# A change to a kernel

A Trainium2 kernel in Tile. Each change is traced through the code before it is run; then its result is given, and at the end why.

## The inputs

From the reference program:

~~~python
D_MODEL = 1024
BATCH = 1
SEQ = 256
DEPTH = 2
EPS = 1e-6
HEAD_DIM = 64
ATTN_Q_HEADS = 8
ATTN_KV_HEADS = 2
ATTN_GROUP = ATTN_Q_HEADS // ATTN_KV_HEADS
ATTN_WIDTH = ATTN_Q_HEADS * HEAD_DIM
KV_WIDTH = ATTN_KV_HEADS * HEAD_DIM
WINDOW = 128
ATTN_BLOCK = WINDOW
ROPE_THETA = 10000.0
SSM_HEADS = 8
SSM_HEAD_DIM = 64
SSM_WIDTH = SSM_HEADS * SSM_HEAD_DIM
SSM_GROUPS = 2
SSM_HEADS_PER_GROUP = SSM_HEADS // SSM_GROUPS
SSM_STATE = 128
CONV_WIDTH = 4
CONV_CH = SSM_WIDTH + 2 * SSM_GROUPS * SSM_STATE
CHUNK = 128
MIX_WIDTH = ATTN_WIDTH + SSM_WIDTH
IN_WIDTH = ATTN_WIDTH + 2 * KV_WIDTH + SSM_WIDTH + CONV_CH + SSM_HEADS
IN_SPLITS = [ATTN_WIDTH,
             ATTN_WIDTH + KV_WIDTH,
             ATTN_WIDTH + 2 * KV_WIDTH,
             ATTN_WIDTH + 2 * KV_WIDTH + SSM_WIDTH,
             ATTN_WIDTH + 2 * KV_WIDTH + SSM_WIDTH + CONV_CH]
FFN_DIM = 2816
N_EXPERTS = 8
TOP_K = 2
EXPERT_DIM = 3584
MOE_BLOCK = 256
N_DENSE = (DEPTH + 1) // 2
~~~

The reference program's inputs, by name, type and shape:

~~~text
x: float32 [1, 256, 1024]
c: float32 [1, 1024]
positions: int32 [1, 256]
ada_w: float32 [2, 1024, 6144]
ada_b: float32 [2, 6144]
norm_mix_g: float32 [2, 1024]
norm_ffn_g: float32 [2, 1024]
w_in: float32 [2, 1024, 2312]
w_out: float32 [2, 1024, 1024]
attn_sinks: float32 [2, 8]
conv_w: float32 [2, 4, 1024]
conv_b: float32 [2, 1024]
dt_bias: float32 [2, 8]
a_log: float32 [2, 8]
d_skip: float32 [2, 8]
ssm_norm_g: float32 [2, 512]
ffn_w_gate: float32 [1, 1024, 2816]
ffn_w_up: float32 [1, 1024, 2816]
ffn_w_down: float32 [1, 2816, 1024]
router_w: float32 [1, 1024, 8]
moe_w_gate: float32 [1, 8, 1024, 3584]
moe_w_up: float32 [1, 8, 1024, 3584]
moe_w_down: float32 [1, 8, 3584, 1024]
final_norm_g: float32 [1024]
~~~

## The kernel

This version passes the check below. Parts that the changes do not touch are left out, as marked.

~~~python
import numpy as np
from contextlib import ExitStack
import concourse.bass as bass
import concourse.tile as tile
from concourse import mybir
F32 = mybir.dt.float32
F32R = mybir.dt.float32r
I32 = mybir.dt.int32
U32 = mybir.dt.uint32
AF = mybir.ActivationFunctionType
OP = mybir.AluOpType
AX = mybir.AxisListType
P = 128
D = 1024
KT = D // P
T = 256
DEPTH = 2
EPS = 1e-6
IN_W = 2312
FFN = 2816
NE = 8
ED = 3584
CAP = P
NEG = -1.0e30
RAW = 2080
RAW_BUFS = 8
SPLIT_BUFS = 5
LOOK = 4
TWO_PI = [6.28125, 0.0019340515136718750, 1.25590001e-06, 1.15e-12]
def two_pi_parts():
    left = 2.0 * np.pi
    parts = []
    for bits in (9, 11, 11):
        e = np.floor(np.log2(left))
        q = 2.0 ** (e - bits + 1)
        v = np.floor(left / q) * q
        parts.append(float(v))
        left -= v
    parts.append(float(np.float32(left)))
    return parts
class Weight:
    def __init__(self, parts, nk, width):
        self.parts, self.half, self.width = parts, nk // 2, width
    def _at(self, which, k):
        t = self.parts[k // self.half][which]
        o = (k % self.half) * self.width
        return t[:, o:o + self.width]
    def hi(self, k, a=0, b=None):
        return self._at(0, k)[:, a:b]
    def lo(self, k, a=0, b=None):
        return self._at(1, k)[:, a:b]
class Stream:
    def __init__(self, nc, raw_pool, split_pool, units):
        self.nc, self.raw_pool, self.split_pool, self.units = nc, raw_pool, split_pool, units
        self.loaded = 0
        self.consumed = 0
        self.done = [False] * len(units)
        self.tiles = {}
        self.parts = {}
# ... lines 60 to 65 left out
    def pump(self):
        while self.consumed < len(self.units) and self.done[self.consumed]:
            self.consumed += 1
        while self.loaded < len(self.units) and self.loaded < self.consumed + RAW_BUFS:
            u = self.units[self.loaded]
            t = self.raw_pool.tile([P, RAW], F32, name="raw")
# ... lines 72 to 79 left out
    def _split(self):
        if self.split_unit is None:
            j = self.split_to
            while j < len(self.units) and self.units[j]["kind"] != "w":
                j += 1
            if j >= self.loaded:
                return False
            self.split_unit, self.split_half = j, 0
            self.parts[j] = []
# ... lines 89 to 92 left out
        hi = self.split_pool.tile([P, RAW // 2], F32R, name="hi")
        lo = self.split_pool.tile([P, RAW // 2], F32R, name="lo")
        nc.scalar.activation(hi[:, :h], t[:, a:a + h], AF.Copy)
        nc.vector.tensor_tensor(lo[:, :h], t[:, a:a + h], hi[:, :h].bitcast(F32), op=OP.subtract)
        self.parts[j].append((hi, lo))
        self.split_half += 1
        self.split_count += 1
# ... lines 100 to 103 left out
    def prime(self, n=LOOK):
        while self.split_count < self.used_count + n and self._split():
            pass
    def take_cols(self, tag):
        parts = self.take(tag, 2).parts
        return [[[parts[n][i][:, k * 512:(k + 1) * 512] for i in range(2)] for k in range(2)] for n in range(2)]
    def take(self, tag, nk):
        j = self.next
        u = self.units[j]
        assert u["kind"] == "w" and u["tag"] == tag, (u["tag"], tag)
        self.next += 1
        while j not in self.parts or len(self.parts[j]) < 2:
            assert self._split()
        return Weight(self.parts.pop(j), nk, u["n"] // nk)
    def used(self):
        self.used_count += 1
        self.prime()
    def take_raw(self, tag):
        j = self.next
        u = self.units[j]
        assert u["kind"] == "raw" and u["tag"] == tag, (u["tag"], tag)
        self.next += 1
        return j, self.tiles[j]
    def release(self, j):
        self.done[j] = True
        self.pump()
def trunk(ctx, tc, x, c, positions, ada_w, ada_b, norm_mix_g, norm_ffn_g, w_in, w_out, attn_sinks,
          conv_w, conv_b, dt_bias, a_log, d_skip, ssm_norm_g, ffn_w_gate, ffn_w_up, ffn_w_down,
          router_w, moe_w_gate, moe_w_up, moe_w_down, final_norm_g, inv_freq, out, dbg=None):
    nc = tc.nc
    V, A, G, PE = nc.vector, nc.scalar, nc.gpsimd, nc.tensor
    const = ctx.enter_context(tc.tile_pool(name="const", bufs=1))
    raw_pool = ctx.enter_context(tc.tile_pool(name="raws", bufs=RAW_BUFS))
    split_pool = ctx.enter_context(tc.tile_pool(name="splits", bufs=SPLIT_BUFS))
    act = ctx.enter_context(tc.tile_pool(name="act", bufs=1))
    psum = ctx.enter_context(tc.tile_pool(name="psum", bufs=1, space=bass.MemoryType.PSUM))
    def ps(tag):
        return psum.tile([P, 512], F32, name="ps_" + tag, tag=tag, bufs={"w": 3, "m": 3, "d": 1, "a": 1}[tag])
    def bcast_rows(src, n, off=0):
        return bass.AP(tensor=src.tensor, offset=src.offset + off, ap=[[0, P], [1, n]])
    units = []
    def add_w(tag, loads, n):
        units.append(dict(kind="w", tag=tag, loads=loads, n=n))
    def add_cols(tag, w2d, c0, width):
        for kh in range(2):
            src = w2d[kh * 512:(kh + 1) * 512, c0:c0 + width].rearrange("(k p) f -> p k f", p=P)
            add_w(tag, [(0, 4 * width, src)], 4 * width)
    def add_rows(tag, w2d, r0, nrow):
        src = w2d[r0:r0 + nrow * P, :].rearrange("(k p) f -> p k f", p=P)
        add_w(tag, [(0, nrow * D, src)], nrow * D)
    def add_ada(l, g, k):
        units.append(dict(kind="raw", tag=("ada", l, g, k), n=2048,
                          loads=[(0, 2048, ada_w[l, k * P:(k + 1) * P, g * 2048:(g + 1) * 2048])]))
    WIN = [("bc", 1792, 520), ("x", 1280, 512), ("q", 0, 512), ("kv", 512, 256), ("z0", 768, 256), ("z1", 1024, 256)]
    def win_units(l):
        out_ = []
        for tag, c0, width in WIN:
            if width == 256:
                src = w_in[l, :, c0:c0 + width].rearrange("(k p) f -> p k f", p=P)
                out_.append(lambda s=src, t=tag: add_w((t, l), [(0, 8 * 256, s)], 8 * 256))
            else:
                for kh in range(2):
                    src = w_in[l, kh * 512:(kh + 1) * 512, c0:c0 + width].rearrange("(k p) f -> p k f", p=P)
                    out_.append(lambda s=src, t=tag, w=width: add_w((t, l), [(0, 4 * w, s)], 4 * w))
        return out_
    FCH = [(i * 512, min(512, FFN - i * 512)) for i in range((FFN + 511) // 512)]
    def ffn_units():
        out_ = []
        for ci, (c0, w) in enumerate(FCH):
            for half in range(0, w, 256):
                for wt, tag in ((ffn_w_gate[0], "g"), (ffn_w_up[0], "u")):
                    src = wt[:, c0 + half:c0 + half + 256].rearrange("(k p) f -> p k f", p=P)
                    out_.append(lambda s=src, t=tag: add_w((t, "ffn"), [(0, 2048, s)], 2048))
                src = ffn_w_down[0, c0 + half:c0 + half + 256, :].rearrange("(k p) f -> p k f", p=P)
                out_.append(lambda s=src: add_w(("d", "ffn"), [(0, 2048, s)], 2048))
        return out_
    def add_ada_half(l, part, k2):
        src = ada_w[l, k2 * 2 * P:(k2 + 1) * 2 * P, 4096 + part * D:4096 + (part + 1) * D].rearrange("(k p) f -> p k f", p=P)
        units.append(dict(kind="raw", tag=("adah", l, part, k2), n=2048, loads=[(0, 2048, src)]))
    WO_ORDER = (2, 3, 0, 1)
    def wo_units(l):
        for kp in WO_ORDER:
            add_rows(("wo", l), w_out[l], kp * 256, 2)
# ... lines 187 to 209 left out
    def add_down(e, ch):
        for hf in range(2):
            r0 = ch * 512 + hf * 256
            if (e, ch, hf) == (NE - 1, 6, 1):
                src = moe_w_down[0, e, r0:r0 + 256, :].rearrange("(k p) f -> p k f", p=P)
                add_w(("d", e), [(n * D, (n + 1) * D, src[:, :, n * 512:(n + 1) * 512]) for n in range(2)], 2048)
            else:
                add_rows(("d", e), moe_w_down[0, e], r0, 2)
    pend_d = None
    for e in range(NE):
        for ch in range(7):
            for wt, tag in ((moe_w_gate, "g"), (moe_w_up, "u")):
                add_cols((tag, e), wt[0, e], ch * 512, 512)
            if pend_d is not None:
                add_down(*pend_d)
            pend_d = (e, ch)
    add_down(*pend_d)
    S = Stream(nc, raw_pool, split_pool, units)
    xtok = act.tile([P, 2, D], F32, name="xtok", tag="A8")
    for b in range(2):
        nc.sync.dma_start(xtok[:, b, :], x[0, b * P:(b + 1) * P, :])
    rows1 = act.tile([P, P], F32, name="rows1", tag="sq", bufs=3)
    rows2 = act.tile([P, P], F32, name="rows2", tag="sq", bufs=3)
# ... lines 233 to 243 left out
    small = const.tile([P, 4, DEPTH * 8], F32)
# ... lines 245 to 247 left out
    pos_i = const.tile([P, 2], I32)
    nc.scalar.dma_start(pos_i, bass.AP(tensor=positions.tensor, offset=positions.offset, ap=[[1, P], [P, 2]]))
    ifr = const.tile([P, 32], F32)
    nc.scalar.dma_start(ifr, bcast_rows(inv_freq, 32))
    rw = const.tile([P, KT, NE], F32)
    nc.scalar.dma_start(rw, router_w[0].rearrange("(k p) e -> p k e", p=P))
    jp = const.tile([P, P], F32)
    G.iota(jp, pattern=[[1, P]], base=0, channel_multiplier=-1, allow_small_or_imprecise_dtypes=True)
    iota_t = const.tile([P, T], F32)
    G.iota(iota_t, pattern=[[1, T]], base=0, channel_multiplier=0, allow_small_or_imprecise_dtypes=True)
    ident = const.tile([P, P], F32)
    V.tensor_scalar(ident, jp, 0.0, None, op0=OP.is_equal)
    tri = const.tile([P, P], F32)
    V.tensor_scalar(tri, jp, 0.0, None, op0=OP.is_ge)
    before = const.tile([P, P], F32)
    V.tensor_scalar(before, jp, 0.0, None, op0=OP.is_gt)
    BF = mybir.dt.bfloat16
    amask2 = const.tile([P, 2, T], BF)
    amask4 = const.tile([P, 4, P], BF)
    dmask4 = const.tile([P, 4, P], BF)
    identb = const.tile([P, P], BF)
# ... lines 269 to 271 left out
    for i in range(4):
        V.tensor_scalar(amask4[:, i, :], jp, 0.0, NEG, op0=OP.is_gt, op1=OP.mult)
        V.tensor_scalar(dmask4[:, i, :], jp, 0.0, NEG, op0=OP.is_lt, op1=OP.mult)
    V.tensor_copy(identb, ident)
    ones = const.tile([P, P], F32)
    V.memset(ones, 1.0)
    sel4 = const.tile([P, 1], F32)
    V.memset(sel4, 1.0 / 32.0)
    tok1 = const.tile([P, 2], F32)
    G.iota(tok1, pattern=[[P, 2]], base=1, channel_multiplier=1, allow_small_or_imprecise_dtypes=True)
    vt = const.tile([P, P], F32)
    p = ps("w")
    PE.transpose(p[:, 0:P], rows1, ident)
    PE.transpose(p[:, P:P + 104], rows2[0:104, :], ident[0:104, 0:104])
    V.tensor_copy(vt, p[:, 0:P])
    adab = const.tile([P, 96], F32)
    V.tensor_copy(adab, p[:, P + 8:P + 104])
    aneg = const.tile([P, DEPTH * 8], F32)
    A.activation(aneg, alog_bc, AF.Exp)
    V.tensor_scalar(aneg, aneg, -1.0, None, op0=OP.mult)
    ct = const.tile([P, KT], F32)
    A.activation(ct, p[:, P:P + 8], AF.Silu)
    xT = const.tile([P, KT, T], F32)
    for b in range(2):
        for h in range(2):
            p = ps("w")
            for k in range(4):
                PE.transpose(p[:, k * P:(k + 1) * P], xtok[:, b, (4 * h + k) * P:(4 * h + k + 1) * P], ident)
            V.tensor_copy(xT[:, 4 * h:4 * h + 4, b * P:(b + 1) * P], p.rearrange("p (k t) -> p k t", k=4))
    cs2 = const.tile([P, 2, 2, 64], F32)
    posf = const.tile([P, 2], F32)
    V.tensor_copy(posf, pos_i)
    tp = two_pi_parts()
    ang = act.tile([P, 2, 32], F32, name="ang", tag="t1a")
    for b in range(2):
        V.tensor_scalar(ang[:, b, :], ifr, posf[:, b:b + 1], None, op0=OP.mult)
    for w_ in range(2):
        kk = act.tile([P, 2, 32], F32, name="kk", tag="t1b")
        quarter = 0.25 if w_ == 0 else 0.0
        MAGIC = 12582912.0
        V.tensor_scalar(kk, ang, 1.0 / (2.0 * np.pi), quarter, op0=OP.mult, op1=OP.add)
        V.tensor_scalar(kk, kk, MAGIC, -MAGIC, op0=OP.add, op1=OP.add)
        r = act.tile([P, 2, 32], F32, name="rr", tag="t1c")
# ... lines 315 to 320 left out
        if w_ == 0:
            A.activation(cs2[:, 0, :, 0:32], r, AF.Sin)
            V.tensor_copy(cs2[:, 0, :, 32:64], cs2[:, 0, :, 0:32])
        else:
            A.activation(cs2[:, 1, :, 32:64], r, AF.Sin)
            V.tensor_scalar(cs2[:, 1, :, 0:32], cs2[:, 1, :, 32:64], -1.0, None, op0=OP.mult)
    modT = [const.tile([P, 48], F32, name=f"modT{l}") for l in range(DEPTH)]
    ada_ps = {}
    def ada_step(l, g, k):
        j, t = S.take_raw(("ada", l, g, k))
        if k == 0:
            ada_ps[0] = ps("a")
        p = ada_ps[0]
        for i in range(4):
            PE.matmul(p[32 * i:32 * i + 32, :], ct[:, k:k + 1].to_broadcast([P, 32]), t[:, i * 512:(i + 1) * 512],
                      start=(k == 0), stop=(k == KT - 1))
        S.release(j)
        if k == KT - 1:
            ada_out(l, g, p)
    ada_acc = {}
    def ada_late(l, g, k):
        j, t = S.take_raw(("ada", l, g, k))
        if k == 0:
            ada_acc[g] = act.tile([P, 2048], F32, name="adacc", tag=("A8", "B8", "xbc")[g])
            V.tensor_scalar(ada_acc[g], t[:, 0:2048], ct[:, 0:1], None, op0=OP.mult)
        else:
            V.scalar_tensor_tensor(ada_acc[g], t[:, 0:2048], ct[:, k:k + 1], ada_acc[g], op0=OP.mult, op1=OP.add)
        S.release(j)
# ... lines 349 to 353 left out
    def ada_out(l, g, p):
        r = act.tile([P, 512], F32, name="adar", tag="adar")
        A.activation(r, p, AF.Copy)
        p2 = ps("a")
        for i in range(4):
            PE.transpose(p2[:, i * P:(i + 1) * P], r[:, i * P:(i + 1) * P], ident)
        pv = p2.rearrange("p (j c) -> p c j", j=4)[:, 0:P:32, :]
        V.tensor_tensor(modT[l][:, g * 16:(g + 1) * 16].rearrange("p (c j) -> p c j", c=4), pv,
                        adab[:, l * 48 + g * 16:l * 48 + (g + 1) * 16].rearrange("p (c j) -> p c j", c=4), op=OP.add)
    def ada_half(l, part, k2):
# ... lines 364 to 374 left out
        if k2 == 3:
            r = act.tile([P, 512], F32, name="adar", tag="adar")
# ... lines 377 to 385 left out
    def mod(l, i):
        return modT[l][:, i * 8:(i + 1) * 8]
    def rsqrt(ss, scale, n, tag):
        v = act.tile([P, 2 * n], F32, name="rs_v", tag="rs_v")
        vh = v[:, n:2 * n]
        ti = act.tile([P, n], I32, name="rs_i", tag="rs_i")
        y = act.tile([P, n], I32, name="rs_y" + tag, tag="rs_y" + tag)
        t = act.tile([P, n], F32, name="rs_t", tag="rs_t")
# ... lines 394 to 403 left out
    class Norm:
        def __init__(self):
            self.p = None
        def add(self, k):
            if self.p is None:
                self.p = ps("m")
            sq = act.tile([P, T], F32, name="sq", tag="sq", bufs=3)
            A.activation(sq, xT[:, k, :], AF.Square)
            i = k % 4
            PE.matmul(self.p[32 * i:32 * i + 32, 0:T], ones[:, 0:32], sq, start=(k < 4), stop=(k >= 4))
        def rstd(self):
            part = act.tile([P, T], F32, name="npart", tag="kT")
            A.activation(part, self.p[:, 0:T], AF.Copy)
            p2 = ps("m")
            for b in range(2):
                PE.matmul(p2[:, b:b + 1], part[:, b * P:(b + 1) * P], sel4, start=True, stop=True)
            return rsqrt(p2[:, 0:2], 1.0 / D, 2, "n")
        def rstd_bc(self):
            y = self.rstd()
            p3 = ps("m")
            for b in range(2):
                PE.matmul(p3[:, b * P:(b + 1) * P], y[:, b:b + 1].to_broadcast([P, P]), ident, start=True, stop=True)
            return p3[:, 0:T]
    def make_amp(l, which):
        amp = act.tile([P, KT], F32, name="amp", tag="amp", bufs=2)
        g = vt[:, col["nmg" if which == 0 else "nfg"] + l * 8:][:, 0:8]
        V.scalar_tensor_tensor(amp, mod(l, 3 * which + 1), 1.0, g, op0=OP.add, op1=OP.mult)
        return amp
    def modulate(norm, l, which, amp):
        r = norm.rstd_bc()
        hi = act.tile([P, KT, T], F32R, name="act_hi", tag="act_hi")
        lo = act.tile([P, KT, T], F32R, name="act_lo", tag="act_lo")
        sh = mod(l, 3 * which)
        for k in range(KT):
            t = act.tile([P, T], F32, name="nt", tag="sq", bufs=3)
            V.scalar_tensor_tensor(t, xT[:, k, :], amp[:, k:k + 1], r, op0=OP.mult, op1=OP.mult)
            A.activation(hi[:, k, :], t, AF.Identity, bias=sh[:, k:k + 1])
            V.scalar_tensor_tensor(lo[:, k, :], t, sh[:, k:k + 1], hi[:, k, :].bitcast(F32), op0=OP.add, op1=OP.subtract)
        return hi, lo
    def mm3(o_, s_hi, s_lo, m_hi, m_lo, start, stop):
        PE.matmul(o_, s_hi, m_hi, start=start, stop=False, skip_group_check=True)
        PE.matmul(o_, s_hi, m_lo, start=False, stop=False, skip_group_check=True)
        PE.matmul(o_, s_lo, m_hi, start=False, stop=stop, skip_group_check=True)
    chains = []
    def spawn(gen):
        chains.append([gen, 0])
    def tick(n=1):
        for _ in range(n):
            for ch in list(chains):
                if ch[1] > 0:
                    ch[1] -= 1
                    continue
                try:
                    w_ = next(ch[0])
                    ch[1] = (w_ or 1) - 1
                except StopIteration:
                    chains.remove(ch)
    def drain():
        while chains:
            tick()
# ... lines 464 to 503 left out
    def hv(t):
        return t.rearrange("p (h d) -> p h d", h=8)
    def per_head(t):
        return t[:, :, None].to_broadcast([P, 8, 64])
    def mixer(l, h):
        xbc = act.tile([P, 8, T], F32, name="xbc", tag="xbc")
        zy = act.tile([P, 2, 2, 512], F32, name="zy", tag="B8")
        zs, yv = zy[:, 0], zy[:, 1]
        xx = act.tile([P, 2, 2, 512], F32, name="xx", tag="A8")
        xs, xd = xx[:, 0], xx[:, 1]
        mix = xs.rearrange("p b (a t) -> p (b a) t", t=T)
        vtok = act.tile([P, 2, P], F32, name="vtok", tag="vtok")
        kr = act.tile([P, 2, P], F32, name="kr", tag="kr")
        qT = xbc[:, 0:4, :]
        hcols = slice(l * 8, (l + 1) * 8)
        dv = act.tile([P, 6, 16], F32, name="dv", tag="dv")
        dta = act.tile([P, 16], F32, name="dta", tag="dta")
        acs = act.tile([P, 16], F32, name="acs", tag="acs")
        nacs = act.tile([P, 16], F32, name="nacs", tag="nacs")
        eac = act.tile([P, 16], F32, name="eac", tag="eac")
        dtr = act.tile([8, T], F32, name="dtr", tag="kT")
        late = {}
        cbm = act.tile([P, 4, P], F32, name="cbm", tag="cbm")
        btok = act.tile([P, 2, P], F32, name="btok", tag="btok")
        gs = act.tile([P, 2, 2], F32, name="gs", tag="gs")
        hp = act.tile([P, 512], F32, name="hp", tag="hp")
        dt = dv[:, 5, :]
        def rope(src, nh, b, dst):
            n = nh * 64
            m1 = act.tile([P, 512], F32, name="rm1", tag="rm", bufs=2)
            m2 = act.tile([P, 512], F32, name="rm2", tag="rm", bufs=2)
# ... lines 535 to 549 left out
        def k_chain(bs):
            for b in range(2):
                rope(bs[b][:, 0:P], 2, b, kr[:, b, :])
                A.activation(vtok[:, b, :], bs[b][:, P:2 * P], AF.Copy)
            yield 1
            p = ps("m")
            for b in range(2):
                PE.transpose(p[:, b * P:(b + 1) * P], kr[:, b, :], ident)
            yield 1
            late["kT"] = act.tile([P, T], F32, name="kT", tag="kT")
            A.activation(late["kT"], p[:, 0:T], AF.Copy)
            ready.add("k")
        def attn_unit(n, g, hf):
# ... lines 563 to 565 left out
            sm = act.tile([P, 512], F32, name="sm", tag="sm", bufs=4)
# ... lines 567 to 576 left out
            st = act.tile([P, 4, 4], F32, name="st", tag="st", bufs=3)
# ... lines 578 to 601 left out
            pt = act.tile([P, nb, nh, P], F32, name="pt", tag="pt", bufs=2)
# ... lines 603 to 614 left out
        def q_chain(bsq):
            qrs = {}
            for b in (1, 0):
                qrs[b] = act.tile([P, 512], F32, name="qr", tag="qr", bufs=2)
# ... lines 619 to 633 left out
        def mix_chain(g):
            yield from wait_for("win", *(("attn",) + u for u in units_a if u[1] == g))
            mhi, mlo = mixed
            i = 2 * g
            A.activation(mhi[:, i:i + 2, :], mix[:, i:i + 2, :], AF.Copy)
            V.tensor_tensor(mlo[:, i:i + 2, :], mix[:, i:i + 2, :], mhi[:, i:i + 2, :].bitcast(F32), op=OP.subtract)
            ready.add(("mix", g))
        def conv(b0, b1, base):
            for i in range(4):
                src = (b0, b1)[i // 2][:, (i % 2) * T:(i % 2 + 1) * T]
                ci = base + i
                cw = [vt[:, col["cw"] + (l * 4 + j) * 8 + ci:][:, 0:1] for j in range(4)]
                cb = vt[:, col["cb"] + l * 8 + ci:][:, 0:1]
                acc = xbc[:, ci, :]
                A.activation(acc, src, AF.Identity, scale=cw[3], bias=cb)
                for s_ in (1, 2, 3):
                    V.scalar_tensor_tensor(acc[:, s_:], src[:, :T - s_], cw[3 - s_], acc[:, s_:], op0=OP.mult, op1=OP.add)
                yield 1
            A.activation(xbc[:, base:base + 4, :], xbc[:, base:base + 4, :], AF.Silu)
# ... lines 653 to 655 left out
        def wait_for(*keys):
            while not all(k in ready for k in keys):
                yield 1
# ... lines 659 to 713 left out
        def decay(ch, g):
# ... lines 715 to 721 left out
            mt = act.tile([P, 4, P], F32, name="mt", tag="mt" if ch == 0 else "sm", bufs=2 if ch == 0 else 4)
# ... lines 723 to 733 left out
        def x_chain(b0, b1):
# ... lines 735 to 737 left out
            xdd = act.tile([P, 512], F32, name="xdd", tag="xdd")
            for b in range(2):
                p = ps("m")
                for i in range(4):
                    PE.transpose(p[:, i * P:(i + 1) * P], xbc[:, i, b * P:(b + 1) * P], ident)
                yield 1
                V.tensor_tensor(hv(xd[:, b, :]), hv(p), per_head(dt[:, b * 8:(b + 1) * 8]), op=OP.mult)
# ... lines 745 to 756 left out
            for ch in range(2):
                y = yv[:, ch, :]
                yield from wait_for(("decay", ch, 0), ("decay", ch, 1))
                yd = ps("m")
                for hh in range(8):
                    PE.matmul(yd[:, hh * 64:(hh + 1) * 64], mts[ch, hh // 4][:, hh % 4, :], xd[:, ch, hh * 64:(hh + 1) * 64],
                              start=True, stop=True)
                if ch == 1:
# ... lines 765 to 770 left out
                if ch == 1:
                    t_ = act.tile([P, 512], F32, name="yo", tag="rm", bufs=2)
# ... lines 773 to 775 left out
        def ssm_out(g):
# ... lines 777 to 780 left out
            for ch in range(2):
                j_ = act.tile([P, 256], F32, name="gj", tag="gj")
# ... lines 783 to 790 left out
            for i in range(2):
                for ch in range(2):
                    o_ = i * T + ch * P
                    PE.transpose(p_[:, o_:o_ + P], yg[:, ch, i * P:(i + 1) * P], ident)
            yield from wait_for("win")
            yield 1
# ... lines 797 to 805 left out
        spawn(bc_chain(*feat_tile(l, h, "bc", 520, True)))
        spawn(x_chain(*feat_tile(l, h, "x", 512, False)[:2]))
        spawn(q_chain(tok_tile(l, h, "q", 512)))
        spawn(k_chain(tok_tile(l, h, "kv", 256)))
# ... lines 810 to 817 left out
        mhi = act.tile([P, KT, T], F32R, name="mx_hi", tag="act_hi")
        mlo = act.tile([P, KT, T], F32R, name="mx_lo", tag="act_lo")
# ... lines 820 to 822 left out
    def out_proj(l, m, norm, route=None):
        mhi, mlo, ready = m
        banks = [ps("w"), ps("w"), ps("w"), ps("d")]
        for n, kp in enumerate(WO_ORDER):
            while (("mix", kp) if kp < 2 else ("ssm", kp - 2)) not in ready:
                tick()
            w = S.take(("wo", l), 2)
            if n == 3 and route:
                route.prepare()
            for k in range(2):
                kk_ = 2 * kp + k
                last = n == 3 and k == 1
                for m_ in range(8):
                    b = banks[m_ // 2][:, (m_ % 2) * T:(m_ % 2 + 1) * T]
                    mm3(b, w.hi(k, m_ * P, (m_ + 1) * P), w.lo(k, m_ * P, (m_ + 1) * P), mhi[:, kk_, :], mlo[:, kk_, :],
                        n == 0 and k == 0 and m_ % 2 == 0, last)
                    if last:
                        V.scalar_tensor_tensor(xT[:, m_, :], b, mod(l, 2)[:, m_:m_ + 1], xT[:, m_, :], op0=OP.mult, op1=OP.add)
                        norm.add(m_)
                        if route:
# ... lines 843 to 846 left out
                tick()
        assert not chains
    def ffn(h, fill):
        hi, lo = h
# ... lines 851 to 854 left out
        def filler():
            count[0] += 1
            for _ in range(ada_at[count[0] - 1]):
                fill.pop(0)()
        def proj(tag, i):
            b = ps("m")
            w = S.take((tag, "ffn"), 8)
            for hf in range(2):
                for m_ in range(2):
                    for k in range(4 * hf, 4 * hf + 4):
                        mm3(b[:, m_ * T:(m_ + 1) * T], w.hi(k, m_ * P, (m_ + 1) * P), w.lo(k, m_ * P, (m_ + 1) * P),
                            hi[:, k, :], lo[:, k, :], k == 0 and m_ == 0, k == KT - 1)
                S.used()
            filler()
            return b
        def down(i, hh, hl):
            w = S.take(("d", "ffn"), 2)
            for k in range(2):
                for m_ in range(8):
                    mm3(dn[m_ // 2][:, (m_ % 2) * T:(m_ % 2 + 1) * T], w.hi(k, m_ * P, (m_ + 1) * P),
                        w.lo(k, m_ * P, (m_ + 1) * P), hh[:, k, :], hl[:, k, :],
                        i == 0 and k == 0 and m_ % 2 == 0, i == nh - 1 and k == 1)
                S.used()
            filler()
        for i in range(nh):
            g = proj("g", i)
            u = proj("u", i)
            sg = act.tile([P, 512], F32, name="sg", tag="rm", bufs=2)
            A.activation(sg, g, AF.Silu)
            V.tensor_tensor(sg, sg, u, op=OP.mult)
            hh = act.tile([P, 2, T], F32R, name="hh", tag="mt", bufs=2)
            hl = act.tile([P, 2, T], F32R, name="hl", tag="pt", bufs=2)
            sgv = sg.rearrange("p (a b) -> p a b", a=2)
            A.activation(hh, sgv, AF.Copy)
            V.tensor_tensor(hl, sgv, hh.bitcast(F32), op=OP.subtract)
            down(i, hh, hl)
        assert not fill
        return dn
    def overflow(cnt_i, slot, gfull, htok_h, htok_l):
        ecol = act.tile([P, 1], F32, name="ecol", tag="ecol")
        V.memset(ecol, 0.0)
        cnt = nc.values_load(cnt_i[0:1, 0:1], min_val=0, max_val=T)
        with tc.If(cnt > CAP):
            with tc.For_i(0, NE, 1) as e:
                overflow_expert(e, ecol, slot, gfull, htok_h, htok_l)
    def overflow_expert(e, ecol, slot, gfull, htok_h, htok_l):
        sel = act.tile([P, NE], F32, name="osel", tag="osel")
        V.tensor_scalar(sel, iota_t[:, 0:NE], ecol, None, op0=OP.is_equal)
        junk = act.tile([P, NE], F32, name="ojunk", tag="ojunk")
        so = act.tile([P, 2], F32, name="oso", tag="oso")
        mvo = act.tile([P, 2, 2], F32, name="omv", tag="omv")
        oh = act.tile([P, 2, P], F32, name="ooh", tag="kr")
# ... lines 907 to 913 left out
        p_ = ps("m")
        for b in range(2):
            PE.matmul(p_[:, 0:2], oh[:, b, :], mvo[:, b, :], start=(b == 0), stop=(b == 1))
        info = act.tile([P, 2], F32, name="oinfo", tag="oinfo")
        V.tensor_copy(info, p_[:, 0:2])
        xg = act.tile([P, KT, P], F32, name="oxg", tag="xbc")
        for k in range(KT):
            p_ = ps("m")
            n = 0
            for src in (htok_h, htok_l):
                for b in range(2):
                    PE.matmul(p_[:, 0:P], src[:, b, k * P:(k + 1) * P].bitcast(F32), oh[:, b, :], start=(n == 0), stop=(n == 3))
                    n += 1
            V.tensor_copy(xg[:, k, :], p_[:, 0:P])
        def load(w, r0, c0):
            t = act.tile([P, 512], F32, name="ow", tag="sm", bufs=4)
            nc.sync.dma_start(t, w[0, bass.ds(e, 1), r0:r0 + P, c0:c0 + 512].rearrange("e p f -> p (e f)"))
            return t
        y = (ps("w"), ps("m"))
        for ch in range(7):
            gu = []
            for w in (moe_w_gate, moe_w_up):
                b = ps("w")
                for k in range(KT):
                    PE.matmul(b, xg[:, k, :], load(w, k * P, ch * 512), start=(k == 0), stop=(k == KT - 1))
                gu.append(b)
            sg = act.tile([P, 512], F32, name="osg", tag="mt", bufs=2)
            A.activation(sg, gu[0], AF.Silu)
            V.tensor_tensor(sg, sg, gu[1], op=OP.mult)
            p_ = ps("m")
            for j in range(4):
                PE.transpose(p_[:, j * P:(j + 1) * P], sg[:, j * P:(j + 1) * P], ident)
            ht = act.tile([P, 512], F32, name="oht_", tag="pt", bufs=2)
            V.tensor_copy(ht, p_)
            for j in range(4):
                for n in range(2):
                    PE.matmul(y[n], ht[:, j * P:(j + 1) * P], load(moe_w_down, ch * 512 + j * P, n * 512),
                              start=(ch == 0 and j == 0), stop=(ch == 6 and j == 3))
        ys = []
        for n in range(2):
            ys.append(act.tile([P, 512], F32, name="oys", tag="qr", bufs=2))
            V.tensor_scalar(ys[n], y[n], info[:, 1:2], None, op0=OP.mult)
        oht = act.tile([P, T], F32, name="ooht", tag="kT")
        V.tensor_scalar(info[:, 0:1], info[:, 0:1], -1.0, None, op0=OP.add)
        V.tensor_scalar(oht, iota_t, info[:, 0:1], None, op0=OP.is_equal)
        for m_ in range(KT):
            p_ = ps("m")
            PE.matmul(p_[:, 0:T], ys[m_ // 4][:, m_ % 4 * P:(m_ % 4 + 1) * P], oht, start=True, stop=True)
            V.scalar_tensor_tensor(xT[:, m_, :], p_[:, 0:T], mod(1, 5)[:, m_:m_ + 1], xT[:, m_, :], op0=OP.mult, op1=OP.add)
    class Route:
        def __init__(self, amp, norm):
            self.amp, self.norm = amp, norm
        def prepare(self):
            amp, sh = self.amp, mod(1, 3)
            xr = act.tile([P, 2, KT, P], F32, name="xr", tag="xbc")
            self.diag, self.shb = xr[:, 0], xr[:, 1].rearrange("p k f -> p (k f)")
            V.tensor_tensor(self.diag, ident[:, None, :].to_broadcast([P, KT, P]), amp[:, :, None].to_broadcast([P, KT, P]),
                            op=OP.mult)
            self.rwa = act.tile([P, KT, NE], F32, name="rwa", tag="rwa")
            V.tensor_tensor(self.rwa, rw, amp[:, :, None].to_broadcast([P, KT, NE]), op=OP.mult)
            self.lb = act.tile([P, NE], F32, name="lb", tag="lb")
            self.mv = act.tile([P, 2, NE, 2], F32, name="mv", tag="mv")
            V.tensor_copy(self.mv[:, :, :, 0], tok1[:, :, None].to_broadcast([P, 2, NE]))
            lb_ps = ps("a")
            for k in range(KT):
                PE.matmul(lb_ps[:, 0:NE], sh[:, k:k + 1].to_broadcast([P, P]), rw[:, k, :], start=(k == 0), stop=(k == KT - 1))
            V.tensor_copy(self.lb, lb_ps[:, 0:NE])
            for hf in range(2):
                p_ = ps("m")
                for k in range(4):
                    kk_ = hf * 4 + k
                    PE.matmul(p_[:, k * P:(k + 1) * P], sh[:, kk_:kk_ + 1].to_broadcast([P, P]), ident, start=True, stop=True)
                A.activation(self.shb[:, hf * 512:(hf + 1) * 512], p_, AF.Copy)
            self.lg = ps("a")
            self.xp = []
        def add(self, k):
            for b in range(2):
                PE.matmul(self.lg[:, b * NE:(b + 1) * NE], xT[:, k, b * P:(b + 1) * P], self.rwa[:, k, :],
                          start=(k == 0 and b == 0), stop=(k == KT - 1), skip_group_check=True)
            if k % 4 == 3:
                hf = k // 4
                for b in range(2):
                    p_ = ps("d" if hf and b else "w")
                    for j in range(4):
                        PE.matmul(p_[:, j * P:(j + 1) * P], xT[:, hf * 4 + j, b * P:(b + 1) * P], self.diag[:, hf * 4 + j, :],
                                  start=True, stop=True)
                    self.xp.append((hf, b, p_))
    def moe(route):
        r = route.norm.rstd()
        lo8 = act.tile([P, 2, NE], F32, name="lo8", tag="lo8")
        mx = act.tile([P, 2, 8], F32, name="mx8", tag="mx8")
        ix = act.tile([P, 2, 8], U32, name="ix8", tag="ix8")
        gg = act.tile([P, 2, 2], F32, name="gg", tag="gg")
        dd = act.tile([P, 3, 2], F32, name="dd", tag="dd")
        oh8 = act.tile([P, 2, 2, NE], F32, name="oh8", tag="oh8")
        og8 = act.tile([P, 2, 2, NE], F32, name="og8", tag="og8")
        gfull = act.tile([P, 2, NE], F32, name="gfull", tag="gfull")
        msk = act.tile([P, 2, NE], F32, name="msk", tag="msk")
        slot = act.tile([P, 2, NE], F32, name="slot", tag="slot")
        for b in range(2):
            V.scalar_tensor_tensor(lo8[:, b, :], route.lg[:, b * NE:(b + 1) * NE], r[:, b:b + 1], route.lb, op0=OP.mult, op1=OP.add)
        for b in range(2):
            V.max(mx[:, b, :], lo8[:, b, :])
        for b in range(2):
            V.max_index(ix[:, b, :], mx[:, b, :], lo8[:, b, :])
        V.tensor_tensor(oh8, iota_t[:, None, None, 0:NE].to_broadcast([P, 2, 2, NE]), ix[:, :, 0:2, None].to_broadcast([P, 2, 2, NE]),
                        op=OP.is_equal)
        V.tensor_tensor(msk, oh8[:, :, 0, :], oh8[:, :, 1, :], op=OP.add)
        pp = ps("m")
        PE.matmul(pp[:, 0:8], before, msk[:, 0, :], start=True, stop=True)
        PE.matmul(pp[:, 8:16], before, msk[:, 1, :], start=True, stop=False)
        PE.matmul(pp[:, 8:16], ones, msk[:, 0, :], start=False, stop=True)
        V.tensor_tensor(slot, pp[:, 0:16].rearrange("p (b e) -> p b e", b=2), msk, op=OP.mult)
        V.scalar_tensor_tensor(slot, msk, -1.0, slot, op0=OP.add, op1=OP.add)
        htok_h = act.tile([P, 2, D], F32R, name="htok_h", tag="A8")
        htok_l = act.tile([P, 2, D], F32R, name="htok_l", tag="B8")
        for hf, b, p_ in route.xp:
            sl = slice(hf * 512, (hf + 1) * 512)
            t = act.tile([P, 512], F32, name="ht", tag="sm", bufs=4)
            V.scalar_tensor_tensor(t, p_, r[:, b:b + 1], route.shb[:, sl], op0=OP.mult, op1=OP.add)
            A.activation(htok_h[:, b, sl], t, AF.Copy)
            (G if (hf, b) != (0, 1) else V).tensor_tensor(htok_l[:, b, sl], t, htok_h[:, b, sl].bitcast(F32), op=OP.subtract)
        V.tensor_tensor(dd[:, 0, :], mx[:, :, 1], mx[:, :, 0], op=OP.subtract)
        A.activation(dd[:, 1, :], dd[:, 0, :], AF.Exp)
        V.tensor_scalar(dd[:, 0, :], dd[:, 1, :], 1.0, None, op0=OP.add)
        V.reciprocal(gg[:, :, 0], dd[:, 0, :])
        V.tensor_tensor(gg[:, :, 1], dd[:, 1, :], gg[:, :, 0], op=OP.mult)
        V.tensor_tensor(og8, oh8, gg[:, :, :, None].to_broadcast([P, 2, 2, NE]), op=OP.mult)
        V.tensor_tensor(gfull, og8[:, :, 0, :], og8[:, :, 1, :], op=OP.add)
        mv = route.mv
        V.tensor_copy(mv[:, :, :, 1], gfull)
        cmax = act.tile([P, 1], F32, name="cmax", tag="cmax")
        cp = ps("m")
        PE.matmul(cp[:, 0:8], ones, msk[:, 0, :], start=True, stop=False)
        PE.matmul(cp[:, 0:8], ones, msk[:, 1, :], start=False, stop=True)
        V.tensor_reduce(cmax, cp[:, 0:8], axis=AX.X, op=OP.max)
        cnt_i = act.tile([P, 1], I32, name="cnt_i", tag="cnt_i")
        V.tensor_copy(cnt_i, cmax)
        inf = act.tile([P, NE, 2], F32, name="inf", tag="inf")
        def onehot(e):
            oh = act.tile([P, 2, 2, P], F32R, name="oh", tag="hp")
            for q in range(2):
                for b in range(2):
                    V.tensor_scalar(oh[:, b, q, :], iota_t[:, 0:P], slot[:, b, e + q:e + q + 1], None, op0=OP.is_equal)
            return oh
        def info(e, oh):
            p_ = ps("m")
            for q in range(2):
                for b in range(2):
                    PE.matmul(p_[:, q * 2:q * 2 + 2], oh[:, b, q, :].bitcast(F32), mv[:, b, e + q, :],
                              start=(b == 0), stop=(b == 1))
            V.tensor_copy(inf[:, e:e + 2, :], p_[:, 0:4].rearrange("p (q c) -> p q c", q=2))
        xg = [act.tile([P, KT, 2, P], F32R, name=t, tag=t) for t in ("act_hi", "act_lo")]
        def gather_part(oh, k2):
            for src, dst in ((htok_h, xg[0]), (htok_l, xg[1])):
# ... lines 1069 to 1075 left out
                if dst is xg[1]:
                    V.tensor_copy(d_, p_)
                else:
                    A.activation(d_, p_, AF.Copy)
        def gather(e, oh):
            return [lambda k2=k2: gather_part(oh, k2) for k2 in range(4)] + [lambda: info(e, oh)]
        pend = []
        def step_pend():
            if pend:
                pend.pop(0)()
        def proj(tag, e, b, parts=()):
            q = e % 2
            parts = list(parts)
            for kh in range(2):
                w = S.take((tag, e), 4)
                for k in range(4):
                    kk_ = kh * 4 + k
                    if parts and k % 2 == 0:
                        parts.pop(0)()
                    mm3(b, xg[0][:, kk_, q, :], xg[1][:, kk_, q, :], w.hi(k), w.lo(k), kk_ == 0, kk_ == KT - 1)
                    if k % 2:
                        S.used()
            while parts:
                parts.pop(0)()
            step_pend()
        def transp(sg):
            p_ = ps("m")
            for j in range(4):
                PE.transpose(p_[:, j * P:(j + 1) * P], sg[:, j * P:(j + 1) * P], ident)
            hh = act.tile([P, 4, P], F32R, name="hh", tag="mt", bufs=2)
            hl = act.tile([P, 4, P], F32R, name="hl", tag="pt", bufs=2)
            pv = p_.rearrange("p (j s) -> p j s", j=4)
            A.activation(hh, pv, AF.Copy)
            V.tensor_tensor(hl, pv, hh.bitcast(F32), op=OP.subtract)
            return hh, hl
        def down(e, ch, y, hh, hl):
            for hf in range(2):
                if (e, ch, hf) == (NE - 1, 6, 1):
                    for n_, w in enumerate(S.take_cols(("d", e))):
                        for k in range(2):
                            mm3(y[n_], hh[:, 2 + k, :], hl[:, 2 + k, :], w[k][0], w[k][1], False, k == 1)
                        S.used()
                    continue
                w = S.take(("d", e), 2)
                for k in range(2):
                    for n_ in range(2):
                        j = hf * 2 + k
                        mm3(y[n_], hh[:, j, :], hl[:, j, :], w.hi(k, n_ * 512, (n_ + 1) * 512),
                            w.lo(k, n_ * 512, (n_ + 1) * 512), ch == 0 and j == 0, ch == 6 and j == 3)
                    S.used()
        def combine(e, y):
            gcol = inf[:, e, 1:2]
            yh, yl = [], []
            for n_ in range(2):
                yh.append(act.tile([P, 512], F32R, name="yh", tag="sm", bufs=4))
                yl.append(act.tile([P, 512], F32R, name="yl", tag="sm", bufs=4))
                A.activation(yh[n_], y[n_], AF.Copy, scale=gcol)
                V.scalar_tensor_tensor(yl[n_], y[n_], gcol, yh[n_].bitcast(F32), op0=OP.mult, op1=OP.subtract)
            oht = act.tile([P, T], F32R, name="oht", tag="kr")
            idx = act.tile([P, 1], F32, name="idx", tag="idx")
            V.tensor_scalar(idx, inf[:, e, 0:1], -1.0, None, op0=OP.add)
            V.tensor_scalar(oht, iota_t, idx, None, op0=OP.is_equal)
            def piece(m2):
                p_ = ps("m")
                for k in range(2):
                    m_ = m2 * 2 + k
                    c0 = m_ % 4 * P
                    PE.matmul(p_[:, k * T:(k + 1) * T], yh[m_ // 4][:, c0:c0 + P], oht, start=True, stop=False)
                    PE.matmul(p_[:, k * T:(k + 1) * T], yl[m_ // 4][:, c0:c0 + P], oht, start=False, stop=True)
                for k in range(2):
                    m_ = m2 * 2 + k
                    V.scalar_tensor_tensor(xT[:, m_, :], p_[:, k * T:(k + 1) * T], mod(1, 5)[:, m_:m_ + 1], xT[:, m_, :],
                                           op0=OP.mult, op1=OP.add)
            return [lambda m2=m2: piece(m2) for m2 in range(4)]
        prev = None
        y = None
        for e in range(NE):
            if e == 4:
                overflow(cnt_i, slot, gfull, htok_h, htok_l)
            parts = gather(0, onehot(0)) if e == 0 else ()
            for ch in range(7):
                g = ps("w")
                proj("g", e, g, parts)
                parts = ()
                if prev is not None:
                    hh, hl = transp(prev[0])
                u = ps("w")
                proj("u", e, u)
                ahead = ch == 6 and e % 2 and e + 1 < NE
                if ahead:
                    oh = onehot(e + 1)
                sg = act.tile([P, 512], F32, name="sg", tag="rm", bufs=2)
                A.activation(sg, g, AF.Silu)
                V.tensor_tensor(sg, sg, u, op=OP.mult)
                if prev is not None:
                    _, pe_, pch, py = prev
                    down(pe_, pch, py, hh, hl)
                    if pch == 6:
                        pend.extend(combine(pe_, py))
                if ch == 0:
                    y = (ps("d"), ps("a"))
                if ahead:
                    for f in gather(e + 1, oh):
                        f()
                prev = (sg, e, ch, y)
        while pend:
            step_pend()
        finish(prev[0], prev[1], prev[3], inf, transp, down)
    def finish(sg, e, y, inf, transp, down):
        rows = act.tile([P, 2, D], F32, name="rows", tag="xbc")
        gate, fgb = rows[:, 0], rows[:, 1]
        nc.scalar.dma_start(fgb, bcast_rows(final_norm_g, D))
        for hf in range(2):
            p_ = ps("m")
            for k in range(4):
                kk_ = hf * 4 + k
                PE.matmul(p_[:, k * P:(k + 1) * P], mod(1, 5)[:, kk_:kk_ + 1].to_broadcast([P, P]), ident, start=True, stop=True)
            A.activation(gate[:, hf * 512:(hf + 1) * 512], p_, AF.Copy)
        oht = act.tile([P, T], F32R, name="oht", tag="kr")
        idx = act.tile([P, 1], F32, name="idx", tag="idx")
        V.tensor_scalar(idx, inf[:, e, 0:1], -1.0, None, op0=OP.add)
        V.tensor_scalar(oht, iota_t, idx, None, op0=OP.is_equal)
        hh, hl = transp(sg)
        banks = {}
        for hf in range(2):
            for b in range(2):
                p_ = ps("m" if (hf, b) == (1, 1) else "w")
                banks[hf, b] = p_
                for k in range(4):
                    PE.matmul(p_[:, k * P:(k + 1) * P], xT[:, hf * 4 + k, b * P:(b + 1) * P], ident,
                              start=(k == 0), stop=False, skip_group_check=True)
        down(e, 6, y, hh, hl)
        gcol = inf[:, e, 1:2]
        ot = act.tile([P, 2, D], F32, name="ot", tag="A8")
        ss = act.tile([P, 2, 2], F32, name="fss", tag="gs")
        sq = act.tile([P, 512], F32, name="fsq", tag="adar")
        for hf in range(2):
            sl = slice(hf * 512, (hf + 1) * 512)
            t = act.tile([P, 512], F32, name="yt", tag="sm", bufs=4)
            yh = act.tile([P, 512], F32R, name="yh", tag="qr", bufs=2)
            yl = act.tile([P, 512], F32R, name="yl", tag="rm", bufs=2)
            V.scalar_tensor_tensor(t, y[hf], gcol, gate[:, sl], op0=OP.mult, op1=OP.mult)
            A.activation(yh, t, AF.Copy)
            V.tensor_tensor(yl, t, yh.bitcast(F32), op=OP.subtract)
            for b in range(2):
                p_ = banks[hf, b]
                for i, w in enumerate((yh, yl)):
                    PE.matmul(p_, oht[:, b * P:(b + 1) * P], w, start=False, stop=(i == 1), skip_group_check=True)
                A.activation(sq, p_, AF.Square, accum_out=ss[:, b, hf:hf + 1])
                V.tensor_tensor(ot[:, b, sl], p_, fgb[:, sl], op=OP.mult)
        tot = act.tile([P, 2], F32, name="ftot", tag="ftot")
        V.tensor_tensor(tot, ss[:, :, 0], ss[:, :, 1], op=OP.add)
        r = rsqrt(tot, 1.0 / D, 2, "n")
        for b in range(2):
            for hf in range(2):
                sl = slice(hf * 512, (hf + 1) * 512)
                if hf:
                    A.activation(ot[:, b, sl], ot[:, b, sl], AF.Copy, scale=r[:, b:b + 1])
                else:
                    V.tensor_scalar(ot[:, b, sl], ot[:, b, sl], r[:, b:b + 1], None, op0=OP.mult)
                nc.sync.dma_start(out[0, b * P:(b + 1) * P, sl], ot[:, b, sl])
# ... lines 1237 to 1254 left out
    for k2 in range(4):
        ada_half(0, 1, k2)
    dn = ffn(h, [lambda n=n: ada_late(1, n // KT, n % KT) for n in range(n_late)])
    norm = Norm()
    for m_ in range(8):
        V.scalar_tensor_tensor(xT[:, m_, :], dn[m_ // 2][:, (m_ % 2) * T:(m_ % 2 + 1) * T], mod(0, 5)[:, m_:m_ + 1],
                               xT[:, m_, :], op0=OP.mult, op1=OP.add)
        norm.add(m_)
    amp = make_amp(1, 0)
# ... lines 1264 to 1269 left out
_INS = ["x", "c", "positions", "ada_w", "ada_b", "norm_mix_g", "norm_ffn_g", "w_in", "w_out", "attn_sinks", "conv_w",
        "conv_b", "dt_bias", "a_log", "d_skip", "ssm_norm_g", "ffn_w_gate", "ffn_w_up", "ffn_w_down", "router_w",
        "moe_w_gate", "moe_w_up", "moe_w_down", "final_norm_g"]
def inv_freq_table():
    return (10000.0 ** (-np.arange(0, 64, 2) / 64.0)).astype(np.float32)
def kernel(**inputs):
    import concourse.bacc as bacc
    from concourse.bass_utils import run_bass_kernel_spmd
    nc = bacc.Bacc("TRN2", target_bir_lowering=False, num_devices=1)
    arrays, args = {}, []
    for name in _INS:
        a = np.ascontiguousarray(inputs[name])
        arrays["in_" + name] = a
        args.append(nc.dram_tensor("in_" + name, a.shape, mybir.dt.from_np(a.dtype), kind="ExternalInput").ap())
    f = inv_freq_table()
    arrays["in_inv_freq"] = f
    args.append(nc.dram_tensor("in_inv_freq", f.shape, mybir.dt.from_np(f.dtype), kind="ExternalInput").ap())
    args.append(nc.dram_tensor("out_0", (1, T, D), F32, kind="ExternalOutput").ap())
# ... lines 1288 to 1292 left out
~~~

## The check

Each version is built for the chip and then run in the instruction-level simulator with its race detector on. The run must end, and the outputs must be finite and agree with the reference within bounds. A version can fail by a data race, a semaphore race, a deadlock, NaN or inf, wrong values, a read of memory that it has not written, or a refusal by the build. The simulator fills memory that was never written with NaN and refuses most reads of bytes that still belong to an earlier tile. Tile gives a tile its slot at its first write; tiles of one tag take their slots in the order in which the code first writes them, while other ready work may be reordered; a deadlock over slots is found when the kernel is built.

## Change 1, to the kernel above

~~~diff
--- before.py
+++ after.py
@@ -137,8 +137,14 @@
     split_pool = ctx.enter_context(tc.tile_pool(name="splits", bufs=SPLIT_BUFS))
     act = ctx.enter_context(tc.tile_pool(name="act", bufs=1))
     psum = ctx.enter_context(tc.tile_pool(name="psum", bufs=1, space=bass.MemoryType.PSUM))
+    ring = {"w": ["w0", "w1", "w2"], "m": ["m0", "m1", "m2"], "d": ["d"], "a": ["a"]}
     def ps(tag):
-        return psum.tile([P, 512], F32, name="ps_" + tag, tag=tag, bufs={"w": 3, "m": 3, "d": 1, "a": 1}[tag])
+        t = ring[tag].pop(0)
+        ring[tag].append(t)
+        return psum.tile([P, 512], F32, name="ps_" + t, tag=t)
+    def keep(tag):
+        t = ring[tag].pop(0)
+        return psum.tile([P, 512], F32, name="ps_" + t, tag=t)
     def bcast_rows(src, n, off=0):
         return bass.AP(tensor=src.tensor, offset=src.offset + off, ap=[[0, P], [1, n]])
     units = []
@@ -929,7 +935,8 @@
             t = act.tile([P, 512], F32, name="ow", tag="sm", bufs=4)
             nc.sync.dma_start(t, w[0, bass.ds(e, 1), r0:r0 + P, c0:c0 + 512].rearrange("e p f -> p (e f)"))
             return t
-        y = (ps("w"), ps("m"))
+        held = {t: ring[t][0] for t in "wm"}
+        y = (keep("w"), keep("m"))
         for ch in range(7):
             gu = []
             for w in (moe_w_gate, moe_w_up):
@@ -953,6 +960,8 @@
         for n in range(2):
             ys.append(act.tile([P, 512], F32, name="oys", tag="qr", bufs=2))
             V.tensor_scalar(ys[n], y[n], info[:, 1:2], None, op0=OP.mult)
+        for t in "wm":
+            ring[t].append(held[t])
         oht = act.tile([P, T], F32, name="ooht", tag="kT")
         V.tensor_scalar(info[:, 0:1], info[:, 0:1], -1.0, None, op0=OP.add)
         V.tensor_scalar(oht, iota_t, info[:, 0:1], None, op0=OP.is_equal)
@@ -1154,6 +1163,8 @@
                 overflow(cnt_i, slot, gfull, htok_h, htok_l)
             parts = gather(0, onehot(0)) if e == 0 else ()
             for ch in range(7):
+                if (e, ch) == (NE - 1, 5):
+                    fin = prefinish(e, inf)
                 g = ps("w")
                 proj("g", e, g, parts)
                 parts = ()
@@ -1178,10 +1189,10 @@
                     for f in gather(e + 1, oh):
                         f()
                 prev = (sg, e, ch, y)
-        while pend:
-            step_pend()
-        finish(prev[0], prev[1], prev[3], inf, transp, down)
-    def finish(sg, e, y, inf, transp, down):
+        assert not pend
+        hh, hl = transp(prev[0])
+        finish(prev[1], prev[3], fin, inf, lambda: down(prev[1], prev[2], prev[3], hh, hl))
+    def prefinish(e, inf):
         rows = act.tile([P, 2, D], F32, name="rows", tag="xbc")
         gate, fgb = rows[:, 0], rows[:, 1]
         nc.scalar.dma_start(fgb, bcast_rows(final_norm_g, D))
@@ -1195,16 +1206,20 @@
         idx = act.tile([P, 1], F32, name="idx", tag="idx")
         V.tensor_scalar(idx, inf[:, e, 0:1], -1.0, None, op0=OP.add)
         V.tensor_scalar(oht, iota_t, idx, None, op0=OP.is_equal)
-        hh, hl = transp(sg)
         banks = {}
-        for hf in range(2):
-            for b in range(2):
-                p_ = ps("m" if (hf, b) == (1, 1) else "w")
-                banks[hf, b] = p_
-                for k in range(4):
-                    PE.matmul(p_[:, k * P:(k + 1) * P], xT[:, hf * 4 + k, b * P:(b + 1) * P], ident,
-                              start=(k == 0), stop=False, skip_group_check=True)
-        down(e, 6, y, hh, hl)
+        for hf, b in ((0, 0), (0, 1), (1, 0)):
+            banks[hf, b] = keep("w" if hf else "m")
+            xbank(hf, b, banks[hf, b])
+        return gate, fgb, oht, banks
+    def xbank(hf, b, p_):
+        for k in range(4):
+            PE.matmul(p_[:, k * P:(k + 1) * P], xT[:, hf * 4 + k, b * P:(b + 1) * P], ident,
+                      start=(k == 0), stop=False, skip_group_check=True)
+    def finish(e, y, fin, inf, last_down):
+        gate, fgb, oht, banks = fin
+        banks[1, 1] = keep("w")
+        xbank(1, 1, banks[1, 1])
+        last_down()
         gcol = inf[:, e, 1:2]
         ot = act.tile([P, 2, D], F32, name="ot", tag="A8")
         ss = act.tile([P, 2, 2], F32, name="fss", tag="gs")
~~~

### Trace

1. Hunks in order.
- `ring` and `ps`: the PSUM tags w (3 bufs), m (3), d and a become eight tags w0..w2, m0..m2, d, a with the pool's `bufs=1`. The name is rotated at each call.
- `keep`: takes a name out of its ring.
- `overflow_expert`: `y` takes one w and one m through `keep`. `held` returns them after the `ys` copies.
- `moe`: at (e, ch) = (7, 5), `prefinish` runs before `g`. The tail becomes an assert, a `transp` and a `finish` with a lambda.
- `prefinish`: rows (xbc), oht (kr), idx, two gate banks, and three kept x banks (m, m, w).
- `xbank` and `finish`: the fourth x bank is a kept w, then the last down.

2. Space. Eight tags of one [128, 512] fp32 tile each take 2048 bytes per partition, so 8 × 2 KiB = 16 KiB. The Trainium skill's PSUM page gives exactly 8 banks of 2 KiB per partition, so the tags fit. The old 3+3+1+1 was also 8.

3. Does fixed rotation demand a bank whose older tile cannot be released? In `out_proj`, the banks take three w and d. If nothing else pops w in between, `Route.add` takes the next w, which is `banks[0]`, for (0,0), then `banks[1]`, `banks[2]` and d. At k=3 the pairs m_ = 0..3 have been read by `V.scalar_tensor_tensor(xT[:, m_, :], b, ...`, so the first two are done; at k=7 the other two are done. Lines 843 to 846 are left out, so the exact call point is not visible. A later call only makes this easier.

4. `Norm.p` is an m tile held over eight `add` calls. Between them the printed loops pop no m. `rstd` then takes another m, and `rstd_bc` a third. `part` copies `self.p` before p2 is written. No cycle.

5. The mixer chains hold banks across `yield`. `q_chain` goes `for b in (1, 0)`, so the q tile popped second may be released first, and a rotated name would then wait on the slower one. Is that a deadlock? It needs the old tile's last reader to depend on the new tile. The printed readers (rope of `bs[b]`, conv of `src`, the copies) depend on SBUF tiles and their own bank; other ready work may be scheduled ahead. The bodies of `feat_tile`, `tok_tile` and parts of `attn_unit`, `ssm_out` and `decay` are left out, so no cycle is shown, and some uncertainty remains.

6. `ffn` holds `dn`, whose allocation is left out. `proj` pops m for g and u; both are read by the Silu and the multiply of the same trip, so the m tile three pops later finds its bank read. Closed by `V.tensor_tensor(sg, sg, u, op=OP.mult)`.

7. `overflow_expert`. `held` reads `ring[t][0]` directly before `keep` pops the same element, so the names agree. With rings of two, trip ch=0 puts gu on the two free w banks; ch=1 reuses the first, which was read by `A.activation(sg, gu[0], AF.Silu)`. `p_` alternates over two m. After the last trip `ys` reads both y banks, and only then are the names appended, so `p_` in the m_ loop may rotate over all three. The body is traced once, so each name is popped and returned once.

8. Is xT final when `prefinish` reads it at (7, 5)? At e=7, ch=0, prev is (sg, 6, 6, y), so `pend.extend(combine(pe_, py))` adds four pieces after both projections. `step_pend` runs once per `proj`: two at ch=1 and two at ch=2. All four pieces are traced before ch=5. The overflow's update is at e=4. Expert 7 is never combined, because its pch=6 falls after the loop. So xT has no later writer, and `assert not pend` holds.

9. Is `inf[:, 7, :]` written? At e=5, ch=6, `ahead` is true and `gather(6, oh)` ends with `info(6, oh)`, which writes `inf[:, e:e + 2, :]` = 6 and 7. At e=7 `e + 1 < NE` is false, so no further gather needs m.

10. SBUF tags. rows uses xbc: the last earlier holders are xr, whose shb was read when htok was built, and the overflow's oxg. No printed later user. oht uses kr and idx uses idx: their last holders belong to `combine(6)`, whose pieces ended at ch=2; neither tag is taken again before `finish` reads oht. `fgb` is filled by DMA and both gate halves by ScalarE before any read.

11. Banks at (7, 5), with m names a, b, c in rotation: the gate takes a and b; `keep` takes c and then a, whose gate copy is traced already; b remains. `keep("w")` leaves two. ch=5 uses both for g and u; ch=6 reuses them after the Silu and the multiply of ch=5. `transp` in ch=5, ch=6 and the tail uses b three times: first after the second gate copy, then each time after the `A.activation(hh, pv, ...)` and `V.tensor_tensor(hl, pv, ...)` of the previous. In the tail, `keep("w")` takes the bank of g(ch=6), which its Silu has read. y stays in d and a.

12. Do the long-open groups survive the matmuls between? The Trainium skill's PSUM page says `first_mm` clears the bits of its own bank only. The three kept banks have left the rings, so no later start=True touches them. In `xbank`, k=0 clears and writes 128 columns; k=1..3 find clear bits and overwrite. The later `PE.matmul(p_, oht..., w, start=False, ...)` finds all 512 columns' bits set on all 128 partitions and adds. The values are x plus the expert's share.

13. Stream order: take calls still run g, u, down(5), then down(6) with `take_cols` at (7, 6, 1). The lambda reads prev after the loop, (sg, 7, 6, y), with hh and hl from the final `transp`, which nothing rewrites. Operands stay legal: TensorE writes PSUM, ScalarE and VectorE read it, and DMA touches SBUF only. Names `gate, fgb, oht, banks` come through `fin`; `xbank` is a closure in `trunk`.

14. Weighing. No printed line gives a fault. The riskiest new access is accumulation into x banks left open from ch=5 to the end; `keep`'s `ring[tag].pop(0)` without an append closes it. The remaining doubt is a slot cycle among the unseen mixer chains under fixed rotation, which would appear as a deadlock in the build. The forecast is a pass.

Verdict before the run: it passes the check (chance of passing: 84 in 100).

### Result

The version passed the check.

## Why change 1 passed

A near version deadlocked:

~~~text
DeadlockException: Deadlock detected!
Tile ps_w1_9998 (needed by I-10001, InstMatmult from kernel.py::944) is waiting for a slot of tag 'w1' of pool 'psum' (bufs=1); all of that tag's slots are held by ps_w1_9912.
Tile ow_10011 (needed by I-10012, InstDMACopy from kernel.py::936) is waiting for a slot of tag 'sm' of pool 'act' (bufs=4); all of that tag's slots are held by ow_10002, ow_10005, ow_10008, ow_9999.
If the tiles on a line above must be live at the same time, raise bufs= for their tag or give some of them another tag.
  line 1300, in kernel: with tile.TileContext(nc) as tc, ExitStack() as ctx:
~~~

From that version to this one:

~~~diff
--- before.py
+++ after.py
@@ -936,5 +936,6 @@
             nc.sync.dma_start(t, w[0, bass.ds(e, 1), r0:r0 + P, c0:c0 + 512].rearrange("e p f -> p (e f)"))
             return t
-        y = (ps("w"), ps("m"))
+        held = {t: ring[t][0] for t in "wm"}
+        y = (keep("w"), keep("m"))
         for ch in range(7):
             gu = []
@@ -960,4 +961,6 @@
             ys.append(act.tile([P, 512], F32, name="oys", tag="qr", bufs=2))
             V.tensor_scalar(ys[n], y[n], info[:, 1:2], None, op0=OP.mult)
+        for t in "wm":
+            ring[t].append(held[t])
         oht = act.tile([P, T], F32, name="ooht", tag="kT")
         V.tensor_scalar(info[:, 0:1], info[:, 0:1], -1.0, None, op0=OP.add)
~~~

The easiest place to break is `y` in `overflow_expert`. Both accumulators stay live from the first down matmul at `ch == 0` to the `ys` copies after `ch == 6`, while gate, up and transpose banks keep rotating. Under the new `ps` each name is one slot (`bufs=1`), and the rotation does not skip a live name.

The near version took `y = (ps("w"), ps("m"))`, which appended the names again. The first gate and up banks took the other two w names, so the gate bank of `ch == 1` came back to y[0]'s name. Counting ids as the body creates them, `ps_w1_9912` is y[0] and the 86 ids after it end at `ps_w1_9998`, the gate bank of `ch == 1`, as the message says. y[0] cannot be released before that gate feeds later down matmuls. The `sm` line follows: the four `ow` tiles wait for gate matmuls that have no bank.

`keep` pops without appending, so gate and up alternate over the two remaining names. `ring[t].append(held[t])` gives the names back after the `ys` copies; without it `prefinish` would empty the m ring (not run).

In the original kernel, tag w with 3 bufs let a new tile take any free slot. The rule comes from the code and the message.

On a chip. No chip run of this version is shown, and a pass in the simulator leaves that open.

The trace in hindsight. The forecast was right. Step 7 decided it: `keep` leaves two w and two m names, gate and up reuse banks already read, and the names return only after `ys`. The near version's message shows the collision that this avoids. Step 11's ring counts also hold: m c and m a kept, b left, two w left until `finish` keeps one. Steps 3, 5 and 6 leaned on left-out lines: the call point of `route.add`, the mixer chains' bodies and the allocation of `dn`. The build settles the doubt of step 5: no slot cycle appears there. Step 14 ranked the long-open x banks as riskiest, while the near version broke on `y`.

To carry over. When one pool tag with several bufs is split into single-slot names handed out in fixed rotation, count the pops between each long-lived tile's own pop and its last read; if they come round to its name and that last read depends on the new tile, check that the name leaves the rotation for that span, and returns afterwards if later code needs it.
